# Backbone with adaptive normalization, sink attention, delta-rule scan and feed-forward layers

A Trainium2 kernel in Tile, and a series of changes to it. Each change is traced through the code, then its result is given.

The kernel holds the residual in SBUF as [128, 4, D] and feeds matmuls from split F32R pairs hi and lo, with PSUM banks handed out by tag through `bank`. In ab_phase, ab_proj makes keys, queries, values and gates, ab_gram and ab_solve prepare 32 x 32 block inverses through DRAM scratch, and ab_attn_proj fills qT and kz. Then attn_a supplies softmax attention slots that are interleaved with the jobs of delta_inverse and delta_scan, which build the triangular inverses and run the recurrence in two directions. TensorE does the matrix products and most transposes, VectorE and ScalarE empty PSUM, GpSimd does memsets and powers, and DMAs move weights and scratch. Tile derives all semaphores from the order in which accesses are written, and a tile waits for a slot of its tag until an earlier holder is released.

## The inputs

The reference program's inputs, by name, type and shape:

~~~text
x: float32 [1, 256, 1024]
c: float32 [1, 1024]
ctx: float32 [1, 256, 1024]
c_ctx: float32 [1024]
ada_w: float32 [2, 1024, 9216]
ada_b: float32 [2, 9216]
ln_g: float32 [2, 3, 1024]
ln_b: float32 [2, 3, 1024]
ffn_w_gu: float32 [2, 2, 1024, 5632]
ffn_w_down: float32 [2, 2, 2816, 1024]
ab_w_in: float32 [1, 1024, 2832]
ab_conv_w: float32 [1, 5, 1536]
ab_a_log: float32 [1, 2, 4]
ab_dt_bias: float32 [1, 2, 4]
ab_gnorm: float32 [1, 128]
ab_sink: float32 [1, 8]
ab_w_out: float32 [1, 1024, 1024]
c_w_in: float32 [1, 1024, 1536]
c_q_norm: float32 [1, 128]
c_k_norm: float32 [1, 128]
c_w_out: float32 [1, 1024, 1024]
~~~

## The kernel

This version passes the check below. Parts that the changes do not touch are left out, as marked.

~~~python
from contextlib import ExitStack, contextmanager
import numpy as np
import concourse.bass as bass
import concourse.tile as tile
from concourse import mybir
from concourse._compat import with_exitstack
from concourse.masks import make_identity
F32 = mybir.dt.float32
F32R = mybir.dt.float32r
AF = mybir.ActivationFunctionType
ALU = mybir.AluOpType
AX = mybir.AxisListType
PSUM = bass.MemoryType.PSUM
DRAM = bass.MemoryType.DRAM
D = 1024
KD = 8
TOK = 512
LAT = 256
DFF = 2816
NFF = 22
HFF = 11
EPS = 1e-6
ALPHA = 4.0 ** 0.25
WR_BUFS = 2
CORE, EXT = 2, 4
LAT_TAGS = ("gu", "gu", "gu", "x")
class Backbone:
    def __init__(self, ctx, tc, io):
        self.ctx, self.tc, self.nc, self.io = ctx, tc, tc.nc, io
        pool = lambda name, bufs=1, **kw: ctx.enter_context(tc.tile_pool(name=name, bufs=bufs, **kw))
# ... lines 31 to 37 left out
    def new_ht(self):
        self.hi = self.res.tile([128, KD, TOK], F32R, tag="hthi", name="ht_hi")
        self.lo = self.res.tile([128, KD, TOK], F32R, tag="htlo", name="ht_lo")
    def phase_pool(self, name):
        return self.tc.tile_pool(name=name, bufs=1, reuse_waits="tile")
    @contextmanager
    def psum(self, **bufs):
        with self.tc.tile_pool(name="ps", bufs=1, space=PSUM, reuse_waits="tile") as self.ps:
            self.ps_bufs = bufs
            yield
    def bank(self, tag, name=None):
        return self.ps.tile([128, 512], F32, tag=tag, name=name or tag, bufs=self.ps_bufs[tag])
    def setup(self):
        nc, c, io = self.nc, self.const, self.io
        self.ident = c.tile([128, 128], F32, name="ident")
        make_identity(nc, self.ident)
        self.mhalf = c.tile([128, 16], F32, name="mhalf")
        nc.gpsimd.memset(self.mhalf, -0.5)
        self.phalf = c.tile([128, 16], F32, name="phalf")
        nc.gpsimd.memset(self.phalf, 0.5)
        self.st = c.tile([128, KD, 32], F32, name="st")
        nc.gpsimd.memset(self.st, 0.0)
        self.cols = c.tile([128, 18, KD, 2], F32, name="cols")
        self.lncol = c.tile([128, 2, 6, KD], F32, name="lncol")
        self.r = self.res.tile([128, 4, D], F32, tag="r", name="r")
        self.new_ht()
        self.gsc = self.dram.tile([6, 2, D], F32, name="gsc")
        cc = c.tile([16, 128], F32, name="cc")
# ... lines 66 to 73 left out
        lg = c.tile([96, 128], F32, name="lg")
# ... lines 75 to 79 left out
    def ada_steps(self, u, startup=False):
# ... lines 81 to 84 left out
        def begin():
            br = self.adp.tile([128, 512], F32, tag="br", name="br", bufs=1)
            nc.gpsimd.memset(br, 0.0)
            for g in range(4):
                l, s = ls[g // 2]
                o = s * D + (g % 2) * 512
                nc.gpsimd.dma_start(
                    out=br[32 * g:32 * g + 2, :], in_=io["ada_b"][l, o:o + 512].partition_broadcast(2)
                )
            state["br"] = br
            state["pt"] = self.bank("x", "pada")
        def step(k):
            if k == 0:
                begin()
            if startup and k >= 2 and k < 6:
                wa = self.wts.tile([128, 2048], F32, tag="wr", name="wa", bufs=WR_BUFS)
            else:
                wa = self.adp.tile([128, 2048], F32, tag="wa", name="wa", bufs=2)
# ... lines 103 to 120 left out
        def end():
            rows = self.adp.tile([128, 512], F32, tag="rows", name="rows", bufs=1)
# ... lines 123 to 143 left out
    def load_gate(self, sub, lat_only=False):
        nc = self.nc
        self.gate = self.row.tile([128, 2, D], F32, tag="gate", name="gate", bufs=1)
# ... lines 147 to 150 left out
    def load_ln(self, sub):
        nc, io = self.nc, self.io
        l, s = divmod(sub, 3)
        self.lnr = (self.lnpool or self.row).tile([128, 2, D], F32, tag="gate", name="lnr", bufs=1)
# ... lines 155 to 157 left out
    def mod_cols(self, sub):
# ... lines 159 to 161 left out
        A = self.const.tile([128, KD, 2], F32, tag="mA", name="mA", bufs=2)
        B = self.const.tile([128, KD, 2], F32, tag="mB", name="mB", bufs=2)
# ... lines 164 to 203 left out
    def h32(self):
        if self.lnpool:
            return self.sp.tile([128, 1024], F32, tag="ws", name="h32", bufs=2)[:, 0:LAT]
        return self.row.tile([128, LAT], F32, tag="h32", name="h32", bufs=3)
    def norm_tb(self, tb):
        nc = self.nc
        x = self.r[:, tb, :]
        st = self.const.tile([128, 2, 6], F32, tag="bns", name="bns", bufs=4)
        for h in range(2):
            nc.vector.bn_stats(out=st[:, h, :], in_=x[:, h * 512:(h + 1) * 512])
        mv = self.const.tile([128, 4], F32, tag="mv", name="mv", bufs=4)
# ... lines 215 to 219 left out
        )
    def affine_tb(self, tb, after):
        nc = self.nc
        x = self.r[:, tb, :]
# ... lines 224 to 226 left out
    def load_w(self, src, eng=None):
        a, b = src.shape[1], src.shape[2]
        t = self.wts.tile([128, 2048], F32, tag="wr", name="wr", bufs=WR_BUFS)
# ... lines 230 to 232 left out
    def split_w(self, raw, ext=False):
# ... lines 234 to 239 left out
        hi = pool.tile([128, 1024], F32R, tag="wh" + x, name="wh", bufs=bufs)
        lo = pool.tile([128, 1024], F32R, tag="wl" + x, name="wl", bufs=bufs)
# ... lines 242 to 256 left out
    def proj(self, pt, hv, lv, rg, m=128):
        t0, t1 = rg
        for k in range(KD):
            self.mm3(
                pt[0:m, t0:t1], (hv[:, k, 0:m], lv[:, k, 0:m]),
                (self.hi[:, k, t0:t1], self.lo[:, k, t0:t1]), k == 0, k == KD - 1,
            )
    def ffn(self, sub, tail, lat_only=False, fill=()):
# ... lines 265 to 268 left out
        NT = LAT if lat_only else TOK
# ... lines 270 to 279 left out
        def evac(c, pts):
            sg = fp.tile([128, NT], F32, tag="sg", name="sg", bufs=2)
# ... lines 282 to 289 left out
        for n, (c0, c1) in enumerate(parts):
            h_hi = fp.tile([128, 8, NT], F32R, tag="hhi", name="hhi")
            h_lo = fp.tile([128, 8, NT], F32R, tag="hlo", name="hlo")
# ... lines 293 to 361 left out
    def add_y(self, pt, t, dh, mul, first):
# ... lines 363 to 365 left out
        tm = self.row.tile([128, 512], F32, tag="tm", name="tm", bufs=2)
# ... lines 367 to 380 left out
        def norm(half):
            for tb in (2 * half, 2 * half + 1):
                self.norm_tb(tb)
        def rows(last):
            self.load_ln(sub)
            for j in affine:
                for tb in (2 * j, 2 * j + 1):
                    self.affine_tb(tb, last)
        def context():
            norm(1)
            rows(self.transpose_tb(1))
# ... lines 392 to 407 left out
    def start_context(self):
        f, self.pending = self.pending, None
        if f:
            f()
    def finish(self, sub, out):
        nc = self.nc
        V = nc.vector
        def tail(tb, operands):
            if operands:
                return
            if tb == 0:
                self.load_ln(sub)
            x = self.r[:, tb, :]
            st = self.const.tile([128, 2, 6], F32, tag="bns", name="bns", bufs=4)
            for h in range(2):
                V.bn_stats(out=st[:, h, :], in_=x[:, h * 512:(h + 1) * 512])
            mv = self.const.tile([128, 4], F32, tag="mv", name="mv", bufs=4)
            V.bn_aggr(out=mv[:, 0:2], in_=st)
            V.tensor_scalar(out=mv[:, 2:3], in0=mv[:, 1:2], scalar1=EPS, scalar2=None, op0=ALU.add)
            nc.gpsimd.tensor_tensor(out=mv[:, 3:4], in0=mv[:, 2:3], in1=self.mhalf[:, 0:1], op=ALU.pow)
            V.scalar_tensor_tensor(
                out=x, in0=x, scalar=mv[:, 0:1], in1=self.lnr[:, 0, :], op0=ALU.subtract, op1=ALU.mult
            )
            for h in range(2):
                xh = x[:, h * 512:(h + 1) * 512]
                V.scalar_tensor_tensor(
                    out=xh, in0=xh, scalar=mv[:, 3:4], in1=self.lnr[:, 1, h * 512:(h + 1) * 512],
                    op0=ALU.mult, op1=ALU.add,
                )
                nc.sync.dma_start(out=out[0, tb * 128:(tb + 1) * 128, h * 512:(h + 1) * 512], in_=xh)
        return tail
# ... lines 439 to 444 left out
    def ab_setup(self):
        nc, io, c, P = self.nc, self.io, self.const, 128
        self.identR = c.tile([P, P], F32R, name="identR")
        nc.vector.tensor_copy(out=self.identR, in_=self.ident)
        self.maskR = c.tile([P, 2, P], F32R, name="maskR")
        self.tri = c.tile([P, 2, P], F32, name="tri")
        tmp = self.row.tile([P, 512], F32, tag="tm", name="tm", bufs=2)[:, 0:P]
# ... lines 452 to 463 left out
        self.ones = c.tile([P, P], F32, name="ones")
        nc.gpsimd.memset(self.ones, 1.0)
        self.sel = c.tile([64, 8], F32R, name="sel")
        V = nc.vector
# ... lines 468 to 470 left out
        cw = self.row.tile([P, 512], F32, tag="tm", name="tm", bufs=2)[0:60, 0:P]
# ... lines 472 to 474 left out
        self.cw = c.tile([P, 5, 12], F32, name="cwc")
        nc.vector.tensor_copy(out=self.cw.rearrange("p j k -> p (j k)"), in_=pt[:, 0:60])
        self.hd = c.tile([P, 2, 8], F32, name="hd")
        nc.gpsimd.dma_start(out=self.hd[:, 0], in_=io["ab_a_log"][0].rearrange("d h -> (d h)").partition_broadcast(P))
        nc.gpsimd.dma_start(out=self.hd[:, 1], in_=io["ab_dt_bias"][0].rearrange("d h -> (d h)").partition_broadcast(P))
        self.gn = c.tile([P, 1], F32, name="gn")
        nc.gpsimd.dma_start(out=self.gn, in_=io["ab_gnorm"][0].rearrange("(p o) -> p o", o=1))
        self.sink = c.tile([P, 8], F32, name="sink")
        nc.gpsimd.dma_start(out=self.sink, in_=io["ab_sink"][0].partition_broadcast(P))
    @contextmanager
    def temps(self, **bufs):
        with self.phase_pool("tmp") as self.tp:
            self.tp_bufs = bufs
            yield
    def tmp(self, tag):
        return self.tp.tile([128, 512], F32, tag=tag, name=tag, bufs=self.tp_bufs[tag])
    def sm(self, shape, name):
        return self.abc.tile(shape, F32, name=name)
    def ab_gates(self, w):
        nc, P = self.nc, 128
        sm = self.sm
        V = nc.vector
        sh = [P, 4, 8]
        bc = lambda v: v.unsqueeze(1).to_broadcast(sh)
        state = {}
        def project(hv, lv):
            pt = self.bank("x", "pg")
            self.proj(pt, hv, lv, (0, TOK), m=16)
            state["gf"] = self.tmp("m")[0:16, :]
            V.tensor_copy(out=state["gf"], in_=pt[0:16, :])
        def scalars():
            pt = self.bank("x", "pgt")
            for tb in range(4):
                nc.tensor.transpose(
                    out=pt[:, tb * 16:(tb + 1) * 16], in_=state["gf"][:, tb * P:(tb + 1) * P],
                    identity=self.ident[:16, :16],
                )
            gt = sm([P, 4, 16], "gt")
            V.tensor_copy(out=gt.rearrange("p a b -> p (a b)"), in_=pt[:, 0:64])
            y, u, s, q, beta, g = (sm(sh, n) for n in ("gy", "gu", "gs", "gq", "beta", "gg"))
            nc.scalar.activation(out=beta, in_=gt[:, :, 0:8], func=AF.Exp, scale=-1.0)
            V.tensor_tensor(out=y, in0=gt[:, :, 8:16], in1=bc(self.hd[:, 1]), op=ALU.add)
            V.scalar_tensor_tensor(out=u, in0=y, scalar=-1.0, in1=y, op0=ALU.mult, op1=ALU.min)
            nc.scalar.activation(out=u, in_=u, func=AF.Exp)
            ea = sm([P, 8], "ea")
            nc.scalar.activation(out=ea, in_=self.hd[:, 0], func=AF.Exp)
            V.tensor_scalar(out=beta, in0=beta, scalar1=1.0, scalar2=None, op0=ALU.add)
            V.reciprocal(out=beta, in_=beta)
            V.tensor_scalar(out=s, in0=u, scalar1=2.0, scalar2=None, op0=ALU.add)
            V.reciprocal(out=s, in_=s)
            V.tensor_tensor(out=s, in0=s, in1=u, op=ALU.mult)
            V.tensor_tensor(out=u, in0=s, in1=s, op=ALU.mult)
            V.tensor_scalar(out=q, in0=u, scalar1=1.0 / 19, scalar2=None, op0=ALU.mult)
            for n in (17, 15, 13, 11, 9, 7, 5, 3):
                V.scalar_tensor_tensor(out=q, in0=q, scalar=1.0 / n, in1=u, op0=ALU.add, op1=ALU.mult)
            V.scalar_tensor_tensor(out=q, in0=q, scalar=1.0, in1=s, op0=ALU.add, op1=ALU.mult)
            V.tensor_scalar(out=y, in0=y, scalar1=0.0, scalar2=None, op0=ALU.max)
            V.scalar_tensor_tensor(out=y, in0=q, scalar=2.0, in1=y, op0=ALU.mult, op1=ALU.add)
            V.scalar_tensor_tensor(out=g, in0=y, scalar=-1.0, in1=bc(ea), op0=ALU.mult, op1=ALU.mult)
            self.beta, state["g"] = beta, g
        def sums():
            g = state["g"]
            pt = self.bank("x", "pgc")
            for d in range(2):
                nc.tensor.matmul(
                    out=pt[:, d * 16:(d + 1) * 16], lhsT=self.tri[:, d], rhs=g[:, :, 4 * d:4 * d + 4],
                    start=True, stop=True,
                )
            nc.tensor.matmul(out=pt[:, 32:64], lhsT=self.ones, rhs=g, start=True, stop=True)
            self.gc, self.neggc = sm(sh, "gc"), sm(sh, "neggc")
            V.tensor_copy(
                out=self.gc.rearrange("p t (d h) -> p d t h", d=2),
                in_=pt[:, 0:32].rearrange("p (d t h) -> p d t h", d=2, t=4),
            )
            V.tensor_scalar(out=self.neggc, in0=self.gc, scalar1=-1.0, scalar2=None, op0=ALU.mult)
            self.egl, self.ekt, self.negegc = sm(sh, "egl"), sm(sh, "ekt"), sm(sh, "negegc")
            V.tensor_copy(out=self.egl, in_=pt[:, 32:64].rearrange("p (t u) -> p t u", t=4))
            V.tensor_tensor(out=self.ekt, in0=self.egl, in1=self.gc, op=ALU.subtract)
        def rows():
            pt = self.bank("x", "pgr")
            for tb in range(4):
                nc.tensor.transpose(
                    out=pt[0:8, tb * P:(tb + 1) * P], in_=self.gc[:, tb, :], identity=self.ident
                )
            self.gr = self.tp.tile([64, 512], F32R, tag="gr", name="gr", bufs=1)
            nc.gpsimd.memset(self.gr.bitcast(F32), 0.0)
            V.tensor_copy(out=self.gr[0:8, :], in_=pt[0:8, :])
            V.tensor_tensor(
                out=self.gr[32:40, :], in0=pt[0:8, :], in1=self.gr[0:8, :].bitcast(F32), op=ALU.subtract
            )
        def exps():
            nc.scalar.activation(out=self.egl, in_=self.egl, func=AF.Exp)
            nc.scalar.activation(out=self.ekt, in_=self.ekt, func=AF.Exp)
            nc.scalar.activation(out=self.negegc, in_=self.gc, func=AF.Exp)
            V.tensor_scalar(out=self.negegc, in0=self.negegc, scalar1=-1.0, scalar2=None, op0=ALU.mult)
            V.tensor_tensor(out=self.aek, in0=self.a2, in1=self.ekt, op=ALU.mult)
        return project, scalars, sums, rows, exps
    def ab_conv(self, pt, ch, dst):
        nc = self.nc
        a = self.tmp("cacc")
        w = lambda j: self.cw[:, j, ch:ch + 1]
        nc.scalar.activation(out=a, in_=pt, func=AF.Copy, scale=w(2))
        av = a.rearrange("p (s t) -> p s t", s=2)
        pv = pt.rearrange("p (s t) -> p s t", s=2)
        for j in (0, 1, 3, 4):
            o = j - 2
            t0, t1 = max(0, -o), LAT - max(0, o)
            nc.vector.scalar_tensor_tensor(
                out=av[:, :, t0:t1], in0=pv[:, :, t0 + o:t1 + o], scalar=w(j), in1=av[:, :, t0:t1],
                op0=ALU.mult, op1=ALU.add,
            )
        nc.scalar.activation(out=dst, in_=a, func=AF.Silu)
    def ab_tok(self, src, name):
        pt = self.bank("x", name)
        for tb in range(4):
            self.nc.tensor.transpose(
                out=pt[:, tb * 128:(tb + 1) * 128], in_=src[:, tb * 128:(tb + 1) * 128], identity=self.ident
            )
        return pt
    def ab_ssq(self, pt, out):
        nc = self.nc
        sq = self.tmp("sq")
        nc.scalar.activation(out=sq, in_=pt, func=AF.Square)
        nc.vector.tensor_reduce(out=out, in_=sq.rearrange("p (t x) -> p t x", t=4), axis=AX.X, op=ALU.add)
    def ab_pow(self, out, in_, e):
        nc = self.nc
        n = int(np.prod(in_.shape[1:]))
        ex = {-0.5: self.mhalf, 0.5: self.phalf}[e]
        nc.gpsimd.tensor_tensor(out=out, in0=in_, in1=ex[:, 0:n].rearrange("p (t h) -> p t h", h=in_.shape[2]), op=ALU.pow)
    def ab_proj(self):
        nc, io, P = self.nc, self.io, 128
        V = nc.vector
        w = io["ab_w_in"][0].rearrange("(k p) f -> p k f", p=P)
        L = self.long
        self.skT = skT = L.tile([P, 4, TOK], F32, name="skT")
        self.sqT = sqT = L.tile([P, 2, 4, TOK], F32, name="sqT")
        self.skt = skt = L.tile([P, 4, 4, P], F32, name="skt")
# ... lines 612 to 620 left out
        def need(n):
            while len(ws) <= min(n, len(jobs) - 1):
                c0, ext = jobs[len(ws)]
                if c0 == 2816:
                    ws.append(self.split_w(self.load_w(w[:, :, c0:c0 + 16]), True))
                    continue
                p = c0 - (c0 % 256)
                if p not in raws:
                    raws.clear()
                    raws[p] = self.load_w(w[:, :, p:p + 256])
                ws.append(self.split_w(raws[p][:, :, c0 - p:c0 - p + P], bool(ext)))
            return ws[min(n, len(jobs) - 1)]
        def chunk(n, tag="pm"):
            need(n + 1)
            pt = self.bank(tag, "pproj")
            self.proj(pt, *ws[n], (0, TOK))
            return pt
        def k_tok(h):
            pk = self.ab_tok(skT[:, h, :], "pkt")
            nc.scalar.activation(out=skt[:, :, h, :], in_=pk.rearrange("p (t x) -> p t x", t=4), func=AF.Copy)
            self.ab_ssq(pk, ssk[:, :, h])
        def q_tok(h):
            self.ab_ssq(self.ab_tok(sqT[:, 0, h, :], "pqt"), ssq[:, :, h])
        project, scalars, sums, rows, exps = self.ab_gates(w)
        need(3)
        pts = []
        for n in range(4):
            pts.append(self.bank("r" if n > 1 else "pm", "pproj"))
            self.proj(pts[n], *ws[n], (0, LAT))
        self.start_context()
# ... lines 651 to 656 left out
                k_tok(n - 1)
        self.vt = vt = L.tile([P, 4, 4, P], F32, tag="gate", name="vt", bufs=1)
        project(*need(4))
        k_tok(3)
        V.tensor_scalar(out=ssk, in0=ssk, scalar1=EPS, scalar2=None, op0=ALU.add)
        self.ab_pow(rk, ssk, -0.5)
        self.ab_pow(rki, ssk, 0.5)
        for h in range(4):
            pt = chunk(5 + h)
            if h == 0:
                scalars()
            self.ab_conv(pt, h, sqT[:, 0, h, :])
            if h:
                q_tok(h - 1)
            if h == 1:
                sums()
                V.tensor_tensor(out=rk, in0=rk, in1=rk, op=ALU.mult)
                V.tensor_tensor(
                    out=self.a2.rearrange("p t (d h) -> p t d h", d=2),
                    in0=self.beta.rearrange("p t (d h) -> p t d h", d=2),
                    in1=rk.unsqueeze(2).to_broadcast([P, 4, 2, 4]), op=ALU.mult,
                )
            if h == 2:
                rows()
        for h in range(4):
            pt = chunk(9 + h)
            zt = self.tmp("m")
            nc.scalar.activation(out=zt, in_=pt, func=AF.Copy)
            nc.sync.dma_start(out=self.zscr[h], in_=zt)
            if h == 0:
                q_tok(3)
                V.tensor_scalar(out=ssq, in0=ssq, scalar1=EPS, scalar2=None, op0=ALU.add)
                self.ab_pow(self.rq, ssq, -0.5)
                V.tensor_scalar(out=self.rq, in0=self.rq, scalar1=float(P) ** -0.5, scalar2=None, op0=ALU.mult)
                exps()
            self.ab_gram(h)
        self.ab_solve_begin()
        vTs = []
        def v_tok(h):
            pv = self.ab_tok(vTs[h], "pvt")
            V.tensor_tensor(
                out=vt[:, :, h, :], in0=pv.rearrange("p (t x) -> p t x", t=4),
                in1=rki[:, :, h].unsqueeze(2).to_broadcast([P, 4, P]), op=ALU.mult,
            )
        for h in range(4):
            pt = chunk(13 + h)
            vTs.append(self.tmp("vT"))
            self.ab_conv(pt, 8 + h, vTs[h])
            zt = self.tmp("m")
            nc.sync.dma_start(out=zt, in_=self.zscr[h])
            nc.scalar.activation(out=zt, in_=zt, func=AF.Silu)
            nc.sync.dma_start(out=self.zscr[h], in_=zt)
# ... lines 709 to 711 left out
    def ab_gram(self, h):
        nc, P = self.nc, 128
        V = nc.vector
        skT, sqT = self.skT, self.sqT
        atp = self.wts.tile([P, 2, 4, P], F32R, tag="whe", name="AT", bufs=EXT).bitcast(F32)
        ptp = self.wts.tile([P, 2, 4, P], F32R, tag="wle", name="PT", bufs=EXT).bitcast(F32)
# ... lines 718 to 733 left out
        for d in (1, 0):
# ... lines 735 to 741 left out
            E = self.tmp("E")
# ... lines 743 to 752 left out
            V.tensor_tensor(out=self.PT[u].rearrange("p t x -> p (t x)"), in0=pQ, in1=E, op=ALU.mult)
            src = self.AT[u]
            if d == 1:
                sT = self.tmp("sT")
                V.transpose(out=sT, in_=src.rearrange("p t x -> p (t x)"))
                src = sT.rearrange("p (t x) -> p t x", t=4)
            for b in range(4):
                s32 = slice(32 * b, 32 * b + 32)
                (nc.sync if b % 2 else nc.gpsimd).dma_start(
                    out=self.scr_out[u, :, b].rearrange("t j i -> j t i"), in_=src[s32, :, s32]
                )
                nc.gpsimd.memset(self.AT[u][s32, :, s32], 0.0)
    def ab_solve_begin(self):
        nc, P = self.nc, 128
        W = self.sp.tile([P, 32, 32], F32, tag="ws", name="W", bufs=2)
        X = self.sp.tile([P, 32, 32], F32, tag="ws", name="X", bufs=2)
        nc.gpsimd.memset(X, 0.0)
        nc.gpsimd.memset(X.rearrange("p a b -> p (a b)")[:, ::33], 1.0)
        nc.sync.dma_start(out=W.rearrange("p a b -> p (a b)"), in_=self.scr_out.rearrange("u t b j i -> (u t b) (j i)"))
        self.W, self.X, self.solved = W, X, 0
    def ab_solve(self, n):
        nc, P = self.nc, 128
        V, W, X = nc.vector, self.W, self.X
        for j in range(self.solved, min(self.solved + n, 31)):
            m, k = j + 1, 31 - j
            pv = self.sp.tile([P, 256], F32, tag="prd", name="prd", bufs=1)[:, 0:m * k].rearrange("p (a b) -> p a b", a=m)
            V.tensor_tensor(
                out=pv, in0=X[:, 0:m, j:j + 1].to_broadcast([P, m, k]),
                in1=W[:, j:j + 1, j + 1:32].to_broadcast([P, m, k]), op=ALU.mult,
            )
            V.tensor_tensor(out=X[:, 0:m, j + 1:32], in0=X[:, 0:m, j + 1:32], in1=pv, op=ALU.subtract)
            self.solved = j + 1
            if j == 30:
                nc.sync.dma_start(
                    out=self.scr_in.rearrange("u t b j i -> (u t b) (j i)"), in_=X.rearrange("p a b -> p (a b)")
                )
    def ab_attn_proj(self, last):
        nc, io, P = self.nc, self.io, 128
        V = nc.vector
        w = io["ab_w_in"][0].rearrange("(k p) f -> p k f", p=P)
        ar = self.res.tile([P, 8, TOK], F32, tag="r", name="ar")
        self.qT, self.kz = ar[:, 0:4], ar[:, 4:8]
        self.va_tok = self.abc.tile([P, 4, 2, 64], F32, name="va_tok")
        rope = self.aw.tile([P, 2, 2, 32], F32, name="ropea")
        nc.gpsimd.dma_start(out=rope, in_=io["rope_a"].rearrange("(t p) c f -> p t c f", p=P))
        kk = [self.aw.tile([P, 2, 2, P], F32, name=f"kk{i}") for i in range(2)]
        for t in kk:
            nc.gpsimd.memset(t, 0.0)
        tmp = lambda: self.aw.tile([P, 512], F32, tag="m", name="m", bufs=3)
        def rot(dst, src, tb, n):
            if tb >= 2:
                nc.scalar.activation(out=dst, in_=src, func=AF.Copy)
                return
            co, si = (rope[:, tb, i, :].unsqueeze(1).to_broadcast([P, n, 32]) for i in range(2))
            t = tmp()
            t1 = t[:, 0:32 * n].rearrange("p (h x) -> p h x", h=n)
            t2 = t[:, 256:256 + 32 * n].rearrange("p (h x) -> p h x", h=n)
            x1, x2 = src[:, :, 0:32], src[:, :, 32:64]
            V.tensor_tensor(out=t1, in0=x1, in1=co, op=ALU.mult)
            V.tensor_tensor(out=t2, in0=x2, in1=si, op=ALU.mult)
            V.tensor_tensor(out=dst[:, :, 0:32], in0=t1, in1=t2, op=ALU.subtract)
            V.tensor_tensor(out=t1, in0=x1, in1=si, op=ALU.mult)
            V.tensor_tensor(out=t2, in0=x2, in1=co, op=ALU.mult)
            V.tensor_tensor(out=dst[:, :, 32:64], in0=t1, in1=t2, op=ALU.add)
        def weights(p):
            raw = self.load_w(w[:, :, 256 * p:256 * p + 256])
            return [self.split_w(raw[:, 4 * x:4 * x + 4, :], self.aw if p == 0 else False) for x in range(2)]
# ... lines 820 to 822 left out
        for n, p in enumerate(order):
            for tb in range(4):
# ... lines 825 to 834 left out
                if p < 2:
                    q = tmp()[:, 0:256]
                    rot(q.rearrange("p (h x) -> p h x", h=4), pt[:, 0:256].rearrange("p (h x) -> p h x", h=4), tb, 4)
                    def finish(p=p, sl=sl, q=q):
                        pq = self.bank("x", "pqT")
                        for c in range(2):
                            nc.tensor.transpose(
                                out=pq[:, c * P:(c + 1) * P], in_=q[:, c * P:(c + 1) * P], identity=self.ident
                            )
                        nc.scalar.activation(
                            out=self.qT[:, 2 * p:2 * p + 2, sl], in_=pq[:, 0:256].rearrange("p (c x) -> p c x", c=2),
                            func=AF.Copy,
                        )
                else:
                    nc.scalar.activation(
                        out=self.va_tok[:, tb].rearrange("p a b -> p (a b)"), in_=pt[:, P:2 * P], func=AF.Copy
                    )
                    t = kk[tb % 2]
                    rot(t[:, :, 0, 0:64], pt[:, 0:P].rearrange("p (h x) -> p h x", h=2), tb, 2)
                    nc.gpsimd.tensor_copy(out=t[:, :, 1, 64:128], in_=t[:, :, 0, 0:64])
                    def finish(sl=sl, t=t):
                        pk = self.bank("x", "pkT")
                        for v in range(4):
                            nc.tensor.transpose(
                                out=pk[:, v * P:(v + 1) * P], in_=t[:, v // 2, v % 2, :], identity=self.ident
                            )
                        nc.scalar.activation(
                            out=self.kz[:, :, sl], in_=pk.rearrange("p (v x) -> p v x", v=4), func=AF.Copy
                        )
                done.pop()()
                done.append(finish)
                self.ab_solve(3)
        self.ab_solve(31)
        done.pop()()
    def split_o(self, c, sl, src):
        nc = self.nc
        nc.scalar.activation(out=self.hi[:, c, sl], in_=src, func=AF.Copy)
        nc.vector.tensor_tensor(
            out=self.lo[:, c, sl], in0=src, in1=self.hi[:, c, sl].bitcast(F32), op=ALU.subtract
        )
    def attn_a(self):
        nc, P = self.nc, 128
        V = nc.vector
        items = [(tb, h) for tb in (2, 3, 0, 1) for h in range(8)]
        state = {}
        def scores(tb, h):
            sl = slice(tb * P, (tb + 1) * P)
            k0 = 0 if tb < 2 else LAT
            nk = TOK - k0
            s = self.bank("dn", "pS")[:, 0:nk]
            nc.tensor.matmul(
                out=s, lhsT=self.qT[:, h // 2, sl], rhs=self.kz[:, 2 * (h // 4) + h % 2, k0:TOK], start=True, stop=True
            )
            if tb < 2:
                m0 = P * (1 - tb)
                nc.tensor.matmul(
                    out=s[:, m0:m0 + P], lhsT=self.identR, rhs=self.maskR[:, 1 - tb],
                    start=False, stop=True, skip_group_check=True,
                )
            st = self.abc.tile([P, 8], F32, tag="ast", name="ast", bufs=6)
            V.tensor_reduce(out=st[:, 0:1], in_=s, axis=AX.X, op=ALU.max)
            V.scalar_tensor_tensor(
                out=st[:, 1:2], in0=st[:, 0:1], scalar=0.125, in1=self.sink[:, h:h + 1], op0=ALU.mult, op1=ALU.max
            )
            V.tensor_scalar(out=st[:, 2:3], in0=st[:, 1:2], scalar1=-1.0, scalar2=None, op0=ALU.mult)
            pe = self.tmp("pexp")[:, 0:nk]
            nc.scalar.activation(out=pe, in_=s, func=AF.Exp, scale=0.125, bias=st[:, 2:3], accum_out=st[:, 3:4])
            nc.scalar.activation(out=st[:, 4:5], in_=self.sink[:, h:h + 1], func=AF.Exp, bias=st[:, 2:3])
            V.tensor_tensor(out=st[:, 5:6], in0=st[:, 3:4], in1=st[:, 4:5], op=ALU.add)
            V.reciprocal(out=st[:, 6:7], in_=st[:, 5:6])
            V.tensor_scalar(out=pe, in0=pe, scalar1=st[:, 6:7], scalar2=None, op0=ALU.mult)
            state[tb, h] = (pe, nk // P, k0 // P)
        def turn(tb, h):
            pe, nb, b0 = state[tb, h]
            pP = self.bank("dn", "pP")
            for b in range(nb):
                nc.tensor.transpose(out=pP[:, b * P:(b + 1) * P], in_=pe[:, b * P:(b + 1) * P], identity=self.ident)
            pT = self.tmp("pT")[:, 0:nb * P]
            if h % 2:
                nc.scalar.activation(out=pT, in_=pP[:, 0:nb * P], func=AF.Copy)
            else:
                V.tensor_copy(out=pT, in_=pP[:, 0:nb * P])
            state[tb, h] = (pT, nb, b0)
        def values(tb, h):
            pT, nb, b0 = state.pop((tb, h))
            half, kv = h % 2, h // 4
            if half == 0:
                state["o"] = self.bank("dn", "pOa")
            pO = state["o"]
            for b in range(nb):
                nc.tensor.matmul(
                    out=pO[64 * half:64 * half + 64, 0:P], lhsT=self.va_tok[:, b0 + b, kv, :],
                    rhs=pT[:, b * P:(b + 1) * P], start=(b == 0), stop=(b == nb - 1),
                    tile_position=(0, 64 * half),
                )
            if half:
                self.split_o(h // 2, slice(tb * P, (tb + 1) * P), pO[:, 0:P])
        def slot(i):
            if i < 32:
                scores(*items[i])
            if 0 <= i - 2 < 32:
                turn(*items[i - 2])
            if 0 <= i - 3 < 32:
                values(*items[i - 3])
        return [lambda i=i: slot(i) for i in range(35)]
    def delta_inverse(self):
        nc, P = self.nc, 128
        V = nc.vector
        flat = lambda t: t.rearrange("p t x -> p (t x)")
        cube = lambda t: t.rearrange("p (t x) -> p t x", t=4)
        self.xv = self.tp.tile([P, 4, 512], F32, name="xv")
        nc.gpsimd.memset(self.xv, 0.0)
        state = {}
        units = [4 * d + h for h in range(4) for d in range(2)]
        def load(n):
            u = units[n]
            a = cube(self.xv[:, n % 4])
            for b in range(4):
                s32 = slice(32 * b, 32 * b + 32)
                (nc.sync if b % 2 else nc.gpsimd).dma_start(
                    out=a[s32, :, s32], in_=self.scr_in[u, :, b].rearrange("t j i -> j t i")
                )
        def begin(n):
            u = units[n]
            a = cube(self.xv[:, n % 4])
            bt = self.tmp("z")
            V.transpose(out=bt, in_=flat(a))
            bt = cube(bt)
            xT, x = (a, bt) if u < 4 else (bt, a)
            pN = self.bank("sc", "pN")
            for tb in range(4):
                nc.tensor.matmul(
                    out=pN[:, tb * P:(tb + 1) * P], lhsT=self.AT[u][:, tb, :], rhs=x[:, tb, :], start=True, stop=True
                )
            N = self.tmp("va")
            nc.scalar.activation(out=N, in_=pN, func=AF.Copy)
            state[n] = (xT, N, xT)
        def step(n, it):
            xT, N, Z = state[n]
            pZ = self.bank("sc", "pZ")
            for tb in range(4):
                nc.tensor.matmul(
                    out=pZ[:, tb * P:(tb + 1) * P], lhsT=N[:, tb * P:(tb + 1) * P], rhs=Z[:, tb, :],
                    start=True, stop=True,
                )
            Zn = self.AT[units[n]] if it == 2 else cube(self.tmp("o"))
            V.tensor_tensor(out=Zn, in0=xT, in1=cube(pZ), op=ALU.subtract)
            state[n] = (xT, N, Zn)
        jobs = []
        for g in range(0, 8, 2):
            for it in range(4):
                for n in (g, g + 1):
                    if it == 0:
                        jobs.append(lambda n=n: (load(n + 2) if n < 6 else None, begin(n)))
                    else:
                        jobs.append(lambda n=n, it=it: step(n, it - 1))
        first = jobs[0]
        jobs[0] = lambda: (load(0), load(1), first())
        return jobs
    def delta_scan(self):
        nc, P = self.nc, 128
        V = nc.vector
# ... lines 997 to 1000 left out
        zero = self.abc.tile([P, P], F32R, name="zeroR")
        V.tensor_scalar(out=zero, in0=self.ident, scalar1=0.0, scalar2=None, op0=ALU.mult)
        zs, va, vs = {}, {}, {}
        def keys(s, d):
# ... lines 1005 to 1011 left out
            for h in range(4):
                nc.tensor.matmul(out=hs(pk, h), lhsT=self.skT[:, h, sl], rhs=hs(S[d], h), start=True, stop=True)
            for h in range(4):
                u = 4 * d + h
                V.scalar_tensor_tensor(
                    out=hs(z, h), in0=hs(pk, h), scalar=self.negegc[:, tb, u:u + 1],
                    in1=self.vt[:, tb, h, :], op0=ALU.mult, op1=ALU.add,
                )
        def solve(s, d):
            tb = order[d][s]
            pY = self.bank("sc", "pY")
            va[d] = self.tmp("va")
            vs[d] = self.xv[:, (2 * s + d) % 4]
            for h in range(4):
                nc.tensor.matmul(
                    out=hs(pY, h), lhsT=self.AT[4 * d + h][:, tb, :], rhs=hs(zs[d], h), start=True, stop=True
                )
            for h in range(4):
                u = 4 * d + h
                if s < 3:
                    V.tensor_scalar(
                        out=hs(vs[d], h), in0=hs(pY, h), scalar1=self.aek[:, tb, u:u + 1], scalar2=None, op0=ALU.mult
                    )
                nc.scalar.activation(out=hs(va[d], h), in_=hs(pY, h), func=AF.Copy, scale=self.a2[:, tb, u:u + 1])
        def update(s, d):
            tb = order[d][s]
            sl = slice(tb * P, (tb + 1) * P)
            So = S[d]
            if s < 3:
# ... lines 1041 to 1043 left out
                if s == 0:
                    Sd[d] = self.sp.tile([P, 2, TOK], F32, tag="ws", name=f"S{d}", bufs=2)
# ... lines 1046 to 1074 left out
        for s in range(4):
            for f in (keys, solve, update):
                for d in range(2):
                    if f is not keys or s:
                        jobs.append(lambda f=f, s=s, d=d: f(s, d))
                    else:
                        f(s, d)
            if s % 2:
                for d in range(2):
                    tb = order[d][s]
                    outs[tb] = {}
                    jobs.append(lambda tb=tb: self.delta_norm(tb, pO.pop(tb), outs[tb]))
                if s == 1:
                    late = [lambda tb=order[d][s]: self.delta_out(tb, outs[tb]) for d in range(2)]
                else:
                    end = [lambda tb=order[d][s]: self.delta_out(tb, outs[tb]) for d in range(2)]
            if s == 2:
                jobs[-2:-2] = late
        return jobs, end
    def delta_norm(self, tb, pO, state):
        nc, P = self.nc, 128
        V = nc.vector
        p3 = pO.rearrange("p (h x) -> p h x", h=4)
        sq = self.tmp("o")
        nc.scalar.activation(out=sq, in_=pO, func=AF.Square)
        st = self.abc.tile([P, 3, 4], F32, tag="dst", name="dst", bufs=2)
        V.tensor_reduce(out=st[:, 0], in_=sq.rearrange("p (h x) -> p h x", h=4), axis=AX.X, op=ALU.add)
        rq = self.rq[:, tb, :]
        V.tensor_tensor(out=st[:, 1], in0=rq, in1=rq, op=ALU.mult)
        V.tensor_tensor(out=st[:, 0], in0=st[:, 0], in1=st[:, 1], op=ALU.mult)
        V.tensor_scalar(out=st[:, 0], in0=st[:, 0], scalar1=1.0 / P, scalar2=EPS, op0=ALU.mult, op1=ALU.add)
        nc.gpsimd.tensor_tensor(out=st[:, 1], in0=st[:, 0], in1=self.mhalf[:, 0:4], op=ALU.pow)
        V.tensor_tensor(out=st[:, 2], in0=st[:, 1], in1=rq, op=ALU.mult)
        state["o"] = o = self.tmp("o")
        state["i"] = V.tensor_tensor(
            out=o.rearrange("p (h x) -> p h x", h=4), in0=p3, in1=st[:, 2].unsqueeze(2).to_broadcast([P, 4, P]),
            op=ALU.mult,
        )
    def delta_out(self, tb, state):
        nc, P = self.nc, 128
        V = nc.vector
        sl = slice(tb * P, (tb + 1) * P)
        z = self.tmp("z")
        i = nc.sync.dma_start(
            out=z.rearrange("p (h x) -> p h x", h=4), in_=self.zscr[:, :, sl].rearrange("h p x -> p h x")
        )
        self.after(i, [state["i"]])
        pt = self.bank("sc", "pOT")
        for h in range(4):
            nc.tensor.transpose(out=pt[:, h * P:(h + 1) * P], in_=state["o"][:, h * P:(h + 1) * P], identity=self.ident)
        V.scalar_tensor_tensor(out=z, in0=pt, scalar=self.gn, in1=z, op0=ALU.mult, op1=ALU.mult)
        z3 = z.rearrange("p (h x) -> p h x", h=4)
        nc.scalar.activation(out=self.hi[:, 4:8, sl], in_=z3, func=AF.Copy)
        V.tensor_tensor(out=self.lo[:, 4:8, sl], in0=z3, in1=self.hi[:, 4:8, sl].bitcast(F32), op=ALU.subtract)
    def ab_phase(self, sub=1):
        tc, nc, io = self.tc, self.nc, self.io
        P = 128
        self.xs = self.dram.tile([P, 4, D], F32, name="xs")
        self.scr_out = self.dram.tile([8, 4, 4, 32, 32], F32, name="scr_out")
        self.scr_in = self.dram.tile([8, 4, 4, 32, 32], F32, name="scr_in")
        self.zscr = self.dram.tile([4, P, TOK], F32, name="zscr")
        wo = io["ab_w_out"][0].rearrange("(k p) f -> p k f", p=P)
        with ExitStack() as st:
            with self.phase_pool("abl") as self.long, self.phase_pool("abc") as self.abc, \
                    self.phase_pool("abs") as self.sp:
                with self.psum(pm=2, x=2, g=1, q=1, r=2):
                    self.ctx_tag, self.lnpool = "x", self.long
                    with self.temps(cacc=2, sq=1, vT=2, E=2, sT=1, m=2):
                        last = self.ab_proj()
                        self.ctx_tag, self.lnpool = "dn", None
                        last()
                    with self.phase_pool("aw") as self.aw:
                        self.ab_attn_proj(lambda: None)
                self.new_ht()
                st.enter_context(self.psum(O=2, sc=2, dn=4))
                with self.temps(z=2, va=2, o=3, pexp=3, pT=2):
                    att = self.attn_a()
                    inv = self.delta_inverse()
                    for i, f in enumerate(inv):
                        f()
                        if i % 2 and att:
                            att.pop(0)()
                    jobs, end = self.delta_scan()
                    n, m = len(att), len(jobs)
                    for i, f in enumerate(jobs):
                        f()
                        while att and (n - len(att)) * m < (i + 1) * n:
# ... lines 1162 to 1167 left out
            with self.phase_pool("aor") as self.row:
                self.r = self.res.tile([P, 4, D], F32, tag="r", name="r")
# ... lines 1170 to 1174 left out
    def after(self, inst, others):
        ins = inst.ins
        for o in others:
            self.tc.add_manual_dep(
                ins, o.ins.name,
                mybir.DependencyInfo(mybir.DependencyClass.NoSync, mybir.DependencyReason.DATA),
                reason="activation table order",
            )
    def mixer_c(self):
        nc, io, P = self.nc, self.io, 128
        V = nc.vector
        w = io["c_w_in"][0].rearrange("(k p) f -> p k f", p=P)
        L = self.long
        qT = L.tile([P, 8, LAT], F32, name="qT")
        kT = L.tile([P, 2, TOK], F32, name="kT")
        vt = L.tile([P, 4, 2, P], F32, name="vtok")
        gam = L.tile([P, 2, P], F32, name="gam")
        nc.gpsimd.dma_start(out=gam[:, 0], in_=io["c_q_norm"][0].partition_broadcast(P))
        nc.gpsimd.dma_start(out=gam[:, 1], in_=io["c_k_norm"][0].partition_broadcast(P))
        rope = L.tile([P, 2, 2, 64], F32, name="ropec")
        nc.gpsimd.dma_start(out=rope, in_=io["rope_c"].rearrange("(t p) c f -> p t c f", p=P))
        def norm_rot(pt, tb, which):
            p3 = pt[:, 0:256].rearrange("p (h x) -> p h x", h=2)
            st = L.tile([P, 3, 2], F32, tag="cst", name="cst", bufs=4)
# ... lines 1199 to 1253 left out
        for h in range(8):
            kv = h // 4
            for tb in range(2):
# ... lines 1257 to 1259 left out
                st = L.tile([P, 4], F32, tag="cst2", name="cst2", bufs=4)
# ... lines 1261 to 1306 left out
INS = [
# ... lines 1308 to 1318 left out
def kernel(**inputs):
# ... lines 1320 to 1326 left out
    for name, a in data.items():
        arrays[f"in_{name}_dram"] = a
        io[name] = nc.dram_tensor(f"in_{name}_dram", a.shape, mybir.dt.from_np(a.dtype), kind="ExternalInput").ap()
    out = nc.dram_tensor("out_0_dram", (1, LAT, D), F32, kind="ExternalOutput").ap()
# ... lines 1331 to 1335 left out
~~~

## The check

Each version is built for the chip and then run in the instruction-level simulator with its race detector on. The run must end, and the outputs must be finite and agree with the reference within bounds. A version can fail by a data race (a PSUM bank conflict among them), a semaphore race, a deadlock, NaN or inf, wrong values, a read of memory that it has not written, or a refusal by the build. The simulator fills memory that was never written with NaN and refuses most reads of bytes that still belong to an earlier tile. Tile gives a tile its slot at its first write; tiles of one tag take their slots in the order in which the code first writes them, while other ready work may be reordered; a deadlock over slots is found when the kernel is built.

## Change 1, to the kernel above

~~~diff
--- before.py
+++ after.py
@@ -948,7 +948,7 @@
         units = [4 * d + h for h in range(4) for d in range(2)]
         def load(n):
             u = units[n]
-            a = cube(self.xv[:, n % 4])
+            a = cube(self.xv[:, n % 3])
             for b in range(4):
                 s32 = slice(32 * b, 32 * b + 32)
                 (nc.sync if b % 2 else nc.gpsimd).dma_start(
@@ -956,7 +956,7 @@
                 )
         def begin(n):
             u = units[n]
-            a = cube(self.xv[:, n % 4])
+            a = cube(self.xv[:, n % 3])
             bt = self.tmp("z")
             V.transpose(out=bt, in_=flat(a))
             bt = cube(bt)
~~~

The change makes load and begin in delta_inverse index self.xv with n % 3 in place of n % 4, while xv keeps four slots and solve keeps its own indexing. Two things are to be checked: whether the slot that load(n + 2) fills holds no xT that a later step still reads, and whether every vs[d] slot that solve picks with (2 * s + d) % 4 is free when written.

`units` gives d = 0 at even n. There `xT, x = (a, bt) if u < 4 else (bt, a)` leaves xT in the xv slot itself, and step reads it as `in0=xT` in three rounds. For a pair g, g + 1 the code writes load(g + 2), begin(g), load(g + 3), begin(g + 1) and then six steps.

load(g + 3) fills slot (g + 3) % 3 = g % 3, the slot of n = g. For g = 0, load(3) brings the blocks of unit 5 into slot 0 behind begin(0) and ahead of step(0, 0). Tile keeps these accesses in written order, so all three steps of unit 0 subtract from unit 5's blocks, and the first Z is those blocks too. load(5) does the same to n = 2 in slot 2, and load(7) to n = 4 in slot 1.

solve writes slots 0 and 1, then 2 and 3, then 0 and 1, after all inverse jobs, so its slots are free. It multiplies by `self.AT[4 * d + h]`, however, and for d = 0 and heads 0, 1 and 2 that is not the inverse.

Verdict: it gives wrong values.

Result: the version gave wrong values.

~~~text
output 0 (1, 256, 1024): relative error 2.473e-01 (under 2e-2 is asked for); farthest at (0, 250, 303): -0.8279540538787842 for 2.487022876739502
~~~

## Change 2, to the kernel above

~~~diff
--- before.py
+++ after.py
@@ -498,12 +498,12 @@
         bc = lambda v: v.unsqueeze(1).to_broadcast(sh)
         state = {}
         def project(hv, lv):
-            pt = self.bank("x", "pg")
+            pt = self.bank("g", "pg")
             self.proj(pt, hv, lv, (0, TOK), m=16)
             state["gf"] = self.tmp("m")[0:16, :]
             V.tensor_copy(out=state["gf"], in_=pt[0:16, :])
         def scalars():
-            pt = self.bank("x", "pgt")
+            pt = self.bank("r", "pgt")
             for tb in range(4):
                 nc.tensor.transpose(
                     out=pt[:, tb * 16:(tb + 1) * 16], in_=state["gf"][:, tb * P:(tb + 1) * P],
@@ -534,7 +534,7 @@
             self.beta, state["g"] = beta, g
         def sums():
             g = state["g"]
-            pt = self.bank("x", "pgc")
+            pt = self.bank("r", "pgc")
             for d in range(2):
                 nc.tensor.matmul(
                     out=pt[:, d * 16:(d + 1) * 16], lhsT=self.tri[:, d], rhs=g[:, :, 4 * d:4 * d + 4],
@@ -551,7 +551,7 @@
             V.tensor_copy(out=self.egl, in_=pt[:, 32:64].rearrange("p (t u) -> p t u", t=4))
             V.tensor_tensor(out=self.ekt, in0=self.egl, in1=self.gc, op=ALU.subtract)
         def rows():
-            pt = self.bank("x", "pgr")
+            pt = self.bank("r", "pgr")
             for tb in range(4):
                 nc.tensor.transpose(
                     out=pt[0:8, tb * P:(tb + 1) * P], in_=self.gc[:, tb, :], identity=self.ident
@@ -642,6 +642,8 @@
         def q_tok(h):
             self.ab_ssq(self.ab_tok(sqT[:, 0, h, :], "pqt"), ssq[:, :, h])
         project, scalars, sums, rows, exps = self.ab_gates(w)
+        self.rope = self.abc.tile([P, 2, 2, 32], F32, name="ropea")
+        nc.gpsimd.dma_start(out=self.rope, in_=io["rope_a"].rearrange("(t p) c f -> p t c f", p=P))
         need(3)
         pts = []
         for n in range(4):
@@ -657,18 +659,17 @@
                 k_tok(n - 1)
         self.vt = vt = L.tile([P, 4, 4, P], F32, tag="gate", name="vt", bufs=1)
         project(*need(4))
+        scalars()
         k_tok(3)
         V.tensor_scalar(out=ssk, in0=ssk, scalar1=EPS, scalar2=None, op0=ALU.add)
         self.ab_pow(rk, ssk, -0.5)
         self.ab_pow(rki, ssk, 0.5)
         for h in range(4):
-            pt = chunk(5 + h)
-            if h == 0:
-                scalars()
+            pt = chunk(5 + h, "pm" if h else "q")
             self.ab_conv(pt, h, sqT[:, 0, h, :])
             if h:
                 q_tok(h - 1)
-            if h == 1:
+            if h == 0:
                 sums()
                 V.tensor_tensor(out=rk, in0=rk, in1=rk, op=ALU.mult)
                 V.tensor_tensor(
@@ -758,7 +759,7 @@
                 src = sT.rearrange("p (t x) -> p t x", t=4)
             for b in range(4):
                 s32 = slice(32 * b, 32 * b + 32)
-                (nc.sync if b % 2 else nc.gpsimd).dma_start(
+                nc.sync.dma_start(
                     out=self.scr_out[u, :, b].rearrange("t j i -> j t i"), in_=src[s32, :, s32]
                 )
                 nc.gpsimd.memset(self.AT[u][s32, :, s32], 0.0)
@@ -775,7 +776,7 @@
         V, W, X = nc.vector, self.W, self.X
         for j in range(self.solved, min(self.solved + n, 31)):
             m, k = j + 1, 31 - j
-            pv = self.sp.tile([P, 256], F32, tag="prd", name="prd", bufs=1)[:, 0:m * k].rearrange("p (a b) -> p a b", a=m)
+            pv = self.aw.tile([P, 256], F32, tag="prd", name="prd", bufs=1)[:, 0:m * k].rearrange("p (a b) -> p a b", a=m)
             V.tensor_tensor(
                 out=pv, in0=X[:, 0:m, j:j + 1].to_broadcast([P, m, k]),
                 in1=W[:, j:j + 1, j + 1:32].to_broadcast([P, m, k]), op=ALU.mult,
@@ -793,11 +794,10 @@
         ar = self.res.tile([P, 8, TOK], F32, tag="r", name="ar")
         self.qT, self.kz = ar[:, 0:4], ar[:, 4:8]
         self.va_tok = self.abc.tile([P, 4, 2, 64], F32, name="va_tok")
-        rope = self.aw.tile([P, 2, 2, 32], F32, name="ropea")
-        nc.gpsimd.dma_start(out=rope, in_=io["rope_a"].rearrange("(t p) c f -> p t c f", p=P))
-        kk = [self.aw.tile([P, 2, 2, P], F32, name=f"kk{i}") for i in range(2)]
-        for t in kk:
-            nc.gpsimd.memset(t, 0.0)
+        rope = self.rope
+        for v in range(4):
+            z = slice(64, P) if v % 2 == 0 else slice(0, 64)
+            nc.gpsimd.memset(self.kz[z, v, :], 0.0)
         tmp = lambda: self.aw.tile([P, 512], F32, tag="m", name="m", bufs=3)
         def rot(dst, src, tb, n):
             if tb >= 2:
@@ -849,18 +849,18 @@
                     nc.scalar.activation(
                         out=self.va_tok[:, tb].rearrange("p a b -> p (a b)"), in_=pt[:, P:2 * P], func=AF.Copy
                     )
-                    t = kk[tb % 2]
-                    rot(t[:, :, 0, 0:64], pt[:, 0:P].rearrange("p (h x) -> p h x", h=2), tb, 2)
-                    nc.gpsimd.tensor_copy(out=t[:, :, 1, 64:128], in_=t[:, :, 0, 0:64])
+                    t = tmp()[:, 0:P]
+                    rot(t.rearrange("p (h x) -> p h x", h=2), pt[:, 0:P].rearrange("p (h x) -> p h x", h=2), tb, 2)
                     def finish(sl=sl, t=t):
                         pk = self.bank("x", "pkT")
+                        nc.tensor.transpose(out=pk[:, 0:P], in_=t, identity=self.ident)
                         for v in range(4):
-                            nc.tensor.transpose(
-                                out=pk[:, v * P:(v + 1) * P], in_=t[:, v // 2, v % 2, :], identity=self.ident
-                            )
-                        nc.scalar.activation(
-                            out=self.kz[:, :, sl], in_=pk.rearrange("p (v x) -> p v x", v=4), func=AF.Copy
-                        )
+                            src = slice(64 * (v // 2), 64 * (v // 2) + 64)
+                            dst = slice(64 * (v % 2), 64 * (v % 2) + 64)
+                            if v % 3:
+                                nc.scalar.activation(out=self.kz[dst, v, sl], in_=pk[src, 0:P], func=AF.Copy)
+                            else:
+                                V.tensor_copy(out=self.kz[dst, v, sl], in_=pk[src, 0:P])
                 done.pop()()
                 done.append(finish)
                 self.ab_solve(3)
@@ -1139,7 +1139,7 @@
                     self.phase_pool("abs") as self.sp:
                 with self.psum(pm=2, x=2, g=1, q=1, r=2):
                     self.ctx_tag, self.lnpool = "x", self.long
-                    with self.temps(cacc=2, sq=1, vT=2, E=2, sT=1, m=2):
+                    with self.temps(cacc=2, sq=2, vT=2, E=2, sT=1, m=2):
                         last = self.ab_proj()
                         self.ctx_tag, self.lnpool = "dn", None
                         last()
~~~

The change moves the gate steps to other PSUM tags and earlier points, moves prd and rope to other pools, and builds kz from one transpose with half-partition copies and zeroed other halves. Two things are to be checked: whether the memsets and copies together write every partition of self.kz with the former layout, and whether the g, q and r banks are released in an order that lets each new user proceed.

The memsets zero `self.kz[z, v, :]`: partitions 64:128 for v = 0 and 2, 0:64 for v = 1 and 3. rot puts both key heads side by side in t, so the single transpose leaves head 0 in partitions 0:64 of pk and head 1 in 64:128. The copies go from 64 * (v // 2) to 64 * (v % 2), exactly the half that the memset skips, with head v // 2 as kk had it. The Trainium skill's page "SBUF — State Buffer" gives each operand its own start address, so v = 1 and v = 2 may shift halves. All 128 partitions are written with the former layout.

Tag r has two banks, first taken by `pts[2]` and `pts[3]`. pgt comes after the loop ending in `k_tok(n - 1)`, which already reads key 2, and pgc comes after `k_tok(3)`, which reads key 3. pgt is emptied into gt before pgc is written, and pgc into gc and egl before pgr. In g, pg is emptied into gf inside project; in q, chunk 5 is emptied by the ab_conv directly behind it. Every release hangs on work written earlier, so each new user proceeds.

Verdict: it passes the check.

Result: the version passed the check.

## Change 3, to the kernel above

~~~diff
--- before.py
+++ after.py
@@ -891,7 +891,7 @@
                     out=s[:, m0:m0 + P], lhsT=self.identR, rhs=self.maskR[:, 1 - tb],
                     start=False, stop=True, skip_group_check=True,
                 )
-            st = self.abc.tile([P, 8], F32, tag="ast", name="ast", bufs=6)
+            st = self.abc.tile([P, 8], F32, tag="ast", name="ast", bufs=4)
             V.tensor_reduce(out=st[:, 0:1], in_=s, axis=AX.X, op=ALU.max)
             V.scalar_tensor_tensor(
                 out=st[:, 1:2], in0=st[:, 0:1], scalar=0.125, in1=self.sink[:, h:h + 1], op0=ALU.mult, op1=ALU.max
@@ -930,25 +930,25 @@
             if half:
                 self.split_o(h // 2, slice(tb * P, (tb + 1) * P), pO[:, 0:P])
         def slot(i):
+            if 0 <= i - 1 < 32:
+                turn(*items[i - 1])
             if i < 32:
                 scores(*items[i])
             if 0 <= i - 2 < 32:
-                turn(*items[i - 2])
-            if 0 <= i - 3 < 32:
-                values(*items[i - 3])
-        return [lambda i=i: slot(i) for i in range(35)]
+                values(*items[i - 2])
+        return [lambda i=i: slot(i) for i in range(34)]
     def delta_inverse(self):
         nc, P = self.nc, 128
         V = nc.vector
         flat = lambda t: t.rearrange("p t x -> p (t x)")
         cube = lambda t: t.rearrange("p (t x) -> p t x", t=4)
-        self.xv = self.tp.tile([P, 4, 512], F32, name="xv")
+        self.xv = self.tp.tile([P, 3, 512], F32, name="xv")
         nc.gpsimd.memset(self.xv, 0.0)
         state = {}
         units = [4 * d + h for h in range(4) for d in range(2)]
         def load(n):
             u = units[n]
-            a = cube(self.xv[:, n % 4])
+            a = cube(self.xv[:, n % 3])
             for b in range(4):
                 s32 = slice(32 * b, 32 * b + 32)
                 (nc.sync if b % 2 else nc.gpsimd).dma_start(
@@ -956,7 +956,7 @@
                 )
         def begin(n):
             u = units[n]
-            a = cube(self.xv[:, n % 4])
+            a = cube(self.xv[:, n % 3])
             bt = self.tmp("z")
             V.transpose(out=bt, in_=flat(a))
             bt = cube(bt)
@@ -1021,7 +1021,7 @@
             tb = order[d][s]
             pY = self.bank("sc", "pY")
             va[d] = self.tmp("va")
-            vs[d] = self.xv[:, (2 * s + d) % 4]
+            vs[d] = self.xv[:, (2 * s + d) % 3]
             for h in range(4):
                 nc.tensor.matmul(
                     out=hs(pY, h), lhsT=self.AT[4 * d + h][:, tb, :], rhs=hs(zs[d], h), start=True, stop=True
@@ -1089,7 +1089,7 @@
                 else:
                     end = [lambda tb=order[d][s]: self.delta_out(tb, outs[tb]) for d in range(2)]
             if s == 2:
-                jobs[-2:-2] = late
+                jobs[-4:-4] = late
         return jobs, end
     def delta_norm(self, tb, pO, state):
         nc, P = self.nc, 128
@@ -1147,7 +1147,7 @@
                         self.ab_attn_proj(lambda: None)
                 self.new_ht()
                 st.enter_context(self.psum(O=2, sc=2, dn=4))
-                with self.temps(z=2, va=2, o=3, pexp=3, pT=2):
+                with self.temps(z=2, va=2, o=3, pexp=2, pT=2):
                     att = self.attn_a()
                     inv = self.delta_inverse()
                     for i, f in enumerate(inv):
~~~

The change shortens the attn_a pipeline by one slot, cuts ast, pexp and xv, and places the late delta_out jobs two jobs earlier in delta_scan. Two things are to be checked: whether the xv slot that load(n + 2) fills is no longer read as xT by any step, and whether delta_out can obtain its z and sc slots when it is written ahead of solve.

For even n, xT is the xv slot itself. load(g + 3) is written ahead of the steps of g and fills slot (g + 3) % 3 = g % 3, so load(3) overwrites the xT of n = 0. This is a fault in the values, but values exist only after the build.

`jobs[-4:-4] = late` at s = 2 puts both delta_out jobs behind keys(2, 0) and keys(2, 1) and ahead of solve(2, 0). Tag z has two slots. keys filled both through `out=hs(z, h)`, and they stay held until solve reads `hs(zs[d], h)`.

The z load of delta_out therefore waits for solve(2, 0). Its transposes need only `state["o"]`, so the two pOT tiles take both sc banks. They are emptied by `V.scalar_tensor_tensor(out=z, in0=pt, scalar=self.gn, in1=z, op0=ALU.mult, op1=ALU.mult)`, which needs the loaded z. solve(2, 0) must first write pY, the next sc tile, and both sc banks are held by pOT. z waits for solve, solve for sc, sc for z: the circle closes while the kernel is built.

Verdict: it deadlocks.

Result: the version deadlocked.

~~~text
DeadlockException: Deadlock detected!
Tile wh_6195 (needed by I-6197, InstActivation from kernel.py::244) is waiting for a slot of tag 'whe' of pool 'wts' (bufs=4); all of that tag's slots are held by AT_3648, AT_3744, AT_3838, AT_3934.
Tile wr_6277 (needed by I-6278, InstDMACopy from kernel.py::231) is waiting for a slot of tag 'wr' (without tag= or offset=, a tile's tag is its name) of pool 'wts' (bufs=2); all of that tag's slots are held by wr_6193, wr_6267.
Tile z_5738 (needed by I-5739, InstDMACopy from kernel.py::1118) is waiting for a slot of tag 'z' (without tag= or offset=, a tile's tag is its name) of pool 'tmp' (bufs=2); all of that tag's slots are held by z_5694, z_5729.
[cut]
~~~

## Change 4, to the kernel above

~~~diff
--- before.py
+++ after.py
@@ -956,7 +956,7 @@
                 )
         def begin(n):
             u = units[n]
-            a = cube(self.xv[:, n % 4])
+            a = cube(self.xv[:, n % 3])
             bt = self.tmp("z")
             V.transpose(out=bt, in_=flat(a))
             bt = cube(bt)
@@ -1021,7 +1021,7 @@
             tb = order[d][s]
             pY = self.bank("sc", "pY")
             va[d] = self.tmp("va")
-            vs[d] = self.xv[:, (2 * s + d) % 4]
+            vs[d] = self.xv[:, (2 * s + d) % 3]
             for h in range(4):
                 nc.tensor.matmul(
                     out=hs(pY, h), lhsT=self.AT[4 * d + h][:, tb, :], rhs=hs(zs[d], h), start=True, stop=True
~~~

The change makes begin and solve index self.xv modulo 3, while load keeps n % 4 and xv keeps four slots. Two things are to be checked: whether each vs[d] that solve writes at (2 * s + d) % 3 stays intact until update has read it, and whether begin(n) reads the slot of xv that load(n) filled for the same unit.

solve writes `vs[d]` only for s < 3: slots 0 and 1 at s = 0, 2 and 0 at s = 1, 1 and 2 at s = 2. Within one s the two directions differ. The jobs run solve for both d, then update for both d, so slot 0 is rewritten by solve(1, 1) only behind update(0, 0). All inverse jobs are written before delta_scan. Each vs[d] stays intact.

load(n) fills slot n % 4, and begin(n) reads slot n % 3. For n = 0, 1 and 2 these agree. For n = 3, load(3) has filled slot 3 while begin(3) reads slot 0. By then the job of begin(2) has written load(4) into slot 0, so begin(3), meant for unit 5, transposes the blocks of unit 2.

The same holds for the rest: begin(4) reads slot 1 with unit 6, begin(5) slot 2 with unit 3, begin(6) slot 0 with unit 2, and begin(7) slot 1 with unit 6. All of it is written, finite memory, so nothing is refused. Five of the eight `self.AT[units[n]]` are built from another unit's blocks, and solve multiplies by them.

Verdict: it gives wrong values.

Result: the version gave wrong values.

~~~text
output 0 (1, 256, 1024): relative error 6.209e-01 (under 2e-2 is asked for); farthest at (0, 188, 1012): -5.71829080581665 for 5.401196479797363
~~~

## Change 5, to the kernel above

~~~diff
--- before.py
+++ after.py
@@ -1115,10 +1115,9 @@
         V = nc.vector
         sl = slice(tb * P, (tb + 1) * P)
         z = self.tmp("z")
-        i = nc.sync.dma_start(
+        nc.sync.dma_start(
             out=z.rearrange("p (h x) -> p h x", h=4), in_=self.zscr[:, :, sl].rearrange("h p x -> p h x")
         )
-        self.after(i, [state["i"]])
         pt = self.bank("sc", "pOT")
         for h in range(4):
             nc.tensor.transpose(out=pt[:, h * P:(h + 1) * P], in_=state["o"][:, h * P:(h + 1) * P], identity=self.ident)
@@ -1147,7 +1146,7 @@
                         self.ab_attn_proj(lambda: None)
                 self.new_ht()
                 st.enter_context(self.psum(O=2, sc=2, dn=4))
-                with self.temps(z=2, va=2, o=3, pexp=3, pT=2):
+                with self.temps(z=2, va=2, o=3, pexp=2, pT=2):
                     att = self.attn_a()
                     inv = self.delta_inverse()
                     for i, f in enumerate(inv):
~~~

The change drops the manual dependency that placed the z load of delta_out behind the last operation of delta_norm, and cuts pexp from three buffers to two. Two things are to be checked: whether scores can obtain a pexp slot although the turn that frees it is written later, and whether the z load still follows the last write of zscr and the release of its slot.

In slot(i), `scores(*items[i])` stands ahead of `turn(*items[i - 2])`. With two pexp slots held by items i - 1 and i - 2, the exponential of item i waits for the transposes of turn(i - 2). These need the finished pe of item i - 2 and a dn bank, and nothing of item i. pP follows pS of item i in tag dn, and of four banks only that pS and one pOa need be held. For the copy, pT of item i - 4 is released by values(i - 4), written in slot(i - 1). turn(i - 2) is ready work, runs ahead, and frees the pexp slot.

The last writes of zscr are the stores behind `func=AF.Silu` in ab_proj. They are written before delta_out, so Tile makes the load wait for them; the dropped edge was NoSync and named `state["i"]`, which writes neither zscr nor z. `jobs[-2:-2] = late` leaves delta_out behind solve(2, 0) and solve(2, 1), whose matmuls read the z tiles of keys. Both z slots are thus released by work written earlier, and the transposes still follow the write of `state["o"]` by its data.

Verdict: it passes the check.

Result: the version passed the check.

## Change 6, on top of change 2

~~~diff
--- before.py
+++ after.py
@@ -677,7 +677,7 @@
                     in0=self.beta.rearrange("p t (d h) -> p t d h", d=2),
                     in1=rk.unsqueeze(2).to_broadcast([P, 4, 2, 4]), op=ALU.mult,
                 )
-            if h == 2:
+            if h == 1:
                 rows()
         for h in range(4):
             pt = chunk(9 + h)
@@ -687,10 +687,10 @@
             if h == 0:
                 q_tok(3)
                 V.tensor_scalar(out=ssq, in0=ssq, scalar1=EPS, scalar2=None, op0=ALU.add)
-                self.ab_pow(self.rq, ssq, -0.5)
-                V.tensor_scalar(out=self.rq, in0=self.rq, scalar1=float(P) ** -0.5, scalar2=None, op0=ALU.mult)
                 exps()
             self.ab_gram(h)
+        self.ab_pow(self.rq, ssq, -0.5)
+        V.tensor_scalar(out=self.rq, in0=self.rq, scalar1=float(P) ** -0.5, scalar2=None, op0=ALU.mult)
         self.ab_solve_begin()
         vTs = []
         def v_tok(h):
@@ -776,7 +776,7 @@
         V, W, X = nc.vector, self.W, self.X
         for j in range(self.solved, min(self.solved + n, 31)):
             m, k = j + 1, 31 - j
-            pv = self.aw.tile([P, 256], F32, tag="prd", name="prd", bufs=1)[:, 0:m * k].rearrange("p (a b) -> p a b", a=m)
+            pv = self.sp.tile([P, 256], F32, tag="prd", name="prd", bufs=1)[:, 0:m * k].rearrange("p (a b) -> p a b", a=m)
             V.tensor_tensor(
                 out=pv, in0=X[:, 0:m, j:j + 1].to_broadcast([P, m, k]),
                 in1=W[:, j:j + 1, j + 1:32].to_broadcast([P, m, k]), op=ALU.mult,
@@ -794,10 +794,11 @@
         ar = self.res.tile([P, 8, TOK], F32, tag="r", name="ar")
         self.qT, self.kz = ar[:, 0:4], ar[:, 4:8]
         self.va_tok = self.abc.tile([P, 4, 2, 64], F32, name="va_tok")
-        rope = self.rope
-        for v in range(4):
-            z = slice(64, P) if v % 2 == 0 else slice(0, 64)
-            nc.gpsimd.memset(self.kz[z, v, :], 0.0)
+        rope = self.aw.tile([P, 2, 2, 32], F32, name="ropea")
+        nc.gpsimd.dma_start(out=rope, in_=io["rope_a"].rearrange("(t p) c f -> p t c f", p=P))
+        kk = [self.aw.tile([P, 2, 2, P], F32, name=f"kk{i}") for i in range(2)]
+        for t in kk:
+            nc.gpsimd.memset(t, 0.0)
         tmp = lambda: self.aw.tile([P, 512], F32, tag="m", name="m", bufs=3)
         def rot(dst, src, tb, n):
             if tb >= 2:
~~~

The change runs rows one chunk earlier, moves the self.rq power behind the ab_gram loop, returns prd to self.sp, and restores the rope and kk tiles of ab_attn_proj in place of the kz memsets. Two things are to be checked: whether self.rq holds its final value before delta_norm reads it, and whether every partition of self.kz is written before scores reads it.

ssq gets its EPS at h = 0 of the second chunk loop, and self.rq is raised and scaled behind the ab_gram loop, still inside ab_proj. delta_norm reads `rq = self.rq[:, tb, :]` in jobs of delta_scan, which ab_phase calls after ab_proj and ab_attn_proj. Tile orders that read behind both writes, so self.rq holds its final value.

In the version it starts from, finish writes `self.kz[dst, v, sl]` with dst = `slice(64 * (v % 2), 64 * (v % 2) + 64)`, 64 partitions for each v. The diff leaves finish alone and removes the memsets of the other halves. The restored memsets zero kk, but finish reads `t = tmp()[:, 0:P]`, so those zeros never reach kz.

Partitions 64:128 of v = 0 and 2, and 0:64 of v = 1 and 3, are never written. ar has tag "r" of self.res, so these bytes still belong to the residual tile r. The first scores call, tb = 2 and h = 0, reads `self.kz[:, 2 * (h // 4) + h % 2, k0:TOK]` over all 128 partitions and meets them at 64:128. On a chip they would multiply the other query head in qT.

Verdict: it reads memory that it has not written, or goes out of bounds.

Result: the version read memory that it had not written, or went out of bounds.

~~~text
RuntimeError: Attempt to read data for sbuf tensor ar_4193 (id: 474) accessed memory that's potentially conflicting with
  - r_91 (line 62, 
~~~
